# A change to a kernel

A Trainium2 kernel in raw Bass. Each change is traced through the code before it is run; then its result is given, and at the end why.

## The inputs

From the reference program:

~~~python
D_MODEL = 1024
BATCH = 1
SEQ = 512
DEPTH = 2
N_MIXERS = 2
N_A = (DEPTH + 1) // 2
N_B = DEPTH // 2
SSM_EXPAND = 2
D_INNER = SSM_EXPAND * D_MODEL
SSM_HEAD_DIM = 64
SSM_HEADS = D_INNER // SSM_HEAD_DIM
SSM_GROUPS = 8
SSM_HPG = SSM_HEADS // SSM_GROUPS
SSM_STATE = 128
CONV_K = 4
CONV_DIM = D_INNER + 2 * SSM_GROUPS * SSM_STATE
SSM_IN_DIM = D_INNER + CONV_DIM + SSM_HEADS
NORM_GROUP = D_INNER // SSM_GROUPS
CHUNK = 128
DT_MIN = 0.001
DT_MAX = 0.1
MLA_HEADS = 16
Q_LORA = 384
KV_LORA = 256
QK_NOPE = 64
QK_ROPE = 32
V_DIM = 64
QK_DIM = QK_NOPE + QK_ROPE
MLA_IN_DIM = Q_LORA + KV_LORA + QK_ROPE
ROPE_THETA = 10000.0
Q_BLOCK = 128
D_FF = 2816
EPS = 1e-6
DEPTH_2 = 1
HEAD_DIM = 64
BLOCK = 128
SWA_Q_HEADS = 8
SWA_KV_HEADS = 2
SWA_GROUP = SWA_Q_HEADS // SWA_KV_HEADS
WINDOW = 128
SWA_WIDTH = SWA_Q_HEADS * HEAD_DIM
KV_WIDTH = SWA_KV_HEADS * HEAD_DIM
LRU_WIDTH = D_MODEL // 4
LRU_BLOCKS = 8
LRU_BLOCK_W = LRU_WIDTH // LRU_BLOCKS
CONV_WIDTH = 4
LRU_C = 8.0
def setup_inputs(seed=0):
    out = dict(first_inputs(seed))
    for name, value in second_inputs(seed + 1).items():
        if name != "x":
            out[name + "_2"] = value
    return out
def setup_inputs(seed=0):
    import zlib
    import numpy as np
    out = dict(_drawn_inputs(seed))
    spreads = {}
    factors = {'mla_q_a_norm': 5.921,
     'mla_kv_a_norm': 3.462,
     'mla_q_norm': 5.507,
     'mla_k_norm': 5.454,
     'lru_ba_2': 64.0,
     'lru_bx_2': 50.66,
     'b_router_group_2': 18.292,
     'b_router_expert_2': 53.933,
     'norm_ffn_2': 2.84,
     'sinks_2': 3.836,
     'conv_b_2': 5.262}
    for name, (base, spread) in spreads.items():
        noise = np.random.default_rng([zlib.crc32(name.encode()), seed]).standard_normal(out[name].shape)
        drawn = base * np.exp(spread * noise) if base else spread * noise
        out[name] = jnp.asarray(drawn.astype(out[name].dtype))
    for name, factor in factors.items():
        out[name] = (out[name] * factor).astype(out[name].dtype)
    return out
~~~

## The kernel

This version passes the check below. Parts that the changes do not touch are left out, as marked.

~~~python
import concourse.bass as bass
import concourse.mybir as mybir
from concourse.alu_op_type import AluOpType as ALU
F32 = mybir.dt.float32
F32R = mybir.dt.float32r
I32 = mybir.dt.int32
ACT = mybir.ActivationFunctionType
AX = mybir.AxisListType.X
P = 128
T = 512
NT = T // P
D = 1024
KD = D // P
# ... lines 14 to 20 left out
CONV_TILES = CONV_DIM // P
# ... lines 22 to 30 left out
N_GROUPS, PER_GROUP, N_EXPERTS, D_EXPERT = 4, 4, 16, 256
NL = N_GROUPS + N_EXPERTS
LRU_C = 8.0
EXTRA = 7
BLOCKS = N_EXPERTS + EXTRA
# ... lines 36 to 43 left out
def span(n):
    return slice(n * P, (n + 1) * P)
def flat(t):
    return t.rearrange("p a b -> p (a b)")
SHARED = {}
for shared, names in (("lru scalar", ("w hi by scalar", "lru u", "lru gate a", "lru gate x", "lru a", "lru a2", "lru tanh", "root", "gelu")),
                      ("lru vector", ("lru margin", "lru conv", "log a", "gated x", "one less a2", "lru", "lam", "decay rate", "csp", "slopes")),
# ... lines 51 to 59 stand in the diff
                      ("head scalar", ("sq q", "sq k", "v stored", "rr log", "rr")),
                      ("head vector", ("sums", "normal")),
                      ("expert load 0", ("acs load 0",)),
                      ("expert load 1", ("acs load 1",)),
                      ("expert load 2", ("acs stored",)),
                      ("expert load 3", ("load first rows",)),
                      ("column", ("mod", "cols", "rounded", "end set", "decay set"))):
# ... lines 67 to 72 left out
        self.te, self.ve, self.ae, self.ge, self.se = nc.tensor, nc.vector, nc.scalar, nc.gpsimd, nc.sync
        self.base = (nc.sbuf_base + 63) // 64 * 64
# ... lines 75 to 82 left out
    def up(self, name, key, by=1):
        sem = self.sem(name)
        name, full = SHARED.get(name, name), name
        self.counts[name] += by
        self.seen[full, key] = self.counts[name]
        return sem, by
    def at(self, name, key):
        sem = self.sem(name)
        if self.values:
            return sem, self.values[name, key]
        return sem, 1
    def last(self, name):
        return self.sem(name), self.counts[SHARED.get(name, name)]
    def sb(self, name, shape, dt=F32):
        size = 4
        for n in shape[1:]:
            size *= n
        if size >= 1024:
            self.base = (self.base + 63) // 64 * 64
        self.n_names += 1
        t = self.nc.alloc_sbuf_tensor_at(f"{name}_{self.n_names}", list(shape), dt, offset=self.base)
        self.base += (size + 31) // 32 * 32
        assert self.base <= self.nc.sbuf_usable_end, (name, self.base)
        return t
    def sb_both(self, name, shape):
        at = self.base
        rounded = self.sb(name, shape, F32R)
        self.base = at
# ... lines 111 to 127 left out
        for half in range(2):
# ... lines 129 to 163 left out
    for stage, units in (("ffn00", ffn(0, 0)), ("ssm", ssm), ("ffn01", ffn(0, 1)), ("ffn10", ffn(1, 0)), ("mla", mla),
                         ("ffn11", ffn(1, 1)), ("mixer", mixer), ("moe", moe)):
# ... lines 166 to 176 left out
    ge = k.ge
# ... lines 178 to 181 left out
    ae = k.ae
    ae.wait_ge(*k.at(f"load {u % SLOTS}", u))
    ae.activation(k.w_hi[:, u % SLOTS, :], k.raw[:, u % SLOTS, :], ACT.Copy).then_inc(*k.up("w hi by scalar", u))
def split_vector(k, u):
    if u < len(k.units):
        k.ve.wait_ge(*k.at("w hi by scalar" if u in k.by_scalar else "w hi", u))
        k.ve.tensor_tensor(k.w_lo[:, u % SLOTS, :], k.raw[:, u % SLOTS, :], k.w_hi[:, u % SLOTS, :].bitcast(F32), ALU.subtract).then_inc(*k.up("split", u))
def block(k, u, b, bank, x, first, stop):
    te = k.te
    x_hi, x_lo = x
    hi, lo = k.w_hi[:, u % SLOTS, span(b)], k.w_lo[:, u % SLOTS, span(b)]
# ... lines 193 to 195 left out
def matmul_unit(k, u, banks, rhs, start=True, stop=True):
    te = k.te
    _, kt, mt = k.units[u]
    te.wait_ge(*k.at("split", u))
    for m, b in enumerate(banks):
        for n in range(kt):
            ins = block(k, u, n * mt + m, b, rhs(n), start and n == 0, stop and n == kt - 1)
# ... lines 203 to 214 stand in the diff
        if between:
            between(n)
SHIFTED = ("mixer", "moe")
def gain(k, stage, m):
    return k.col("norm_w", NORM_AT[stage] * KD + m)
def norm_tensor(k, stage):
    te = k.te
    te.wait_ge(*k.at("summed", (stage, KD - 1)))
# ... lines 223 to 225 left out
def inverse_rms_scalar(k, stage, n, bank):
    ae = k.ae
    ae.wait_ge(*k.at("ones read", stage))
    ae.activation(k.nr[:, :], k.bank[bank][:, :], ACT.Ln, bias=k.eps[:, 0:1], scale=1.0 / n).then_inc(*k.up("log", stage))
    ae.wait_ge(*k.last("log"))
    ae.activation(k.nr[:, :], k.nr[:, :], ACT.Exp, scale=-0.5).then_inc(*k.up("inverse rms", stage))
# ... lines 232 to 234 left out
    ve = k.ve
# ... lines 236 to 246 left out
def norm_scalar(k, stage, shift, between=None):
    ae = k.ae
# ... lines 249 to 258 left out
def residual_vector(k, tag, m, bank, gate, following=None, rows=None):
    ve = k.ve
# ... lines 261 to 269 left out
    ve = k.ve
# ... lines 271 to 276 left out
    ve.tensor_tensor(k.nacc[:, :], k.nacc[:, :], k.nsq[:, m % 2, :], ALU.add).then_inc(*k.up("summed", (following, m)))
def residual_scalar(k, tag, m, following):
    ae = k.ae
# ... lines 280 to 287 left out
    rows = [("norm_w", d["norm_w"].rearrange("a b (k p) -> (a b k) p", p=P), 48),
            ("ssm_conv_b", d["ssm_conv_b"].rearrange("a (k p) -> (a k) p", p=P), 32),
            ("ssm_norm_w", d["ssm_norm_w"].rearrange("a (k p) -> (a k) p", p=P), 16),
            ("q_a", d["mla_q_a_norm"].rearrange("a (k p) -> (a k) p", p=P), 3),
            ("kv_a", d["mla_kv_a_norm"].rearrange("a (k p) -> (a k) p", p=P), 2),
            ("norm_mix", d["norm_mix_2"].rearrange("a (k p) -> (a k) p", p=P), 8),
# ... lines 294 to 304 left out
    k.col_at, placed = {}, []
# ... lines 306 to 314 left out
    sb = k.sb
    k.bank = [k.nc.alloc_psum_tensor(f"bank{b}", [P, T], F32) for b in range(8)]
    k.x = sb("x", [P, KD, T])
    k.h_at = k.base
    k.h_hi = sb("h_hi", [P, KD, T], F32R)
    k.h_lo = sb("h_lo", [P, KD, T], F32R)
    k.h_end = k.base
    k.ring_at = k.base
# ... lines 323 to 331 left out
    k.ident = sb("ident", [P, P])
# ... lines 333 to 337 left out
    k.cols = sb("cols", [P, 3, P])
    k.eps = sb("eps", [P, 1])
# ... lines 340 to 351 left out
    k.base = k.stage_at
def setup_pool(k):
    ge = k.ge
# ... lines 355 to 362 left out
    ge.affine_select(out=k.ident[:, :], in_=k.ident[:, :], compare_op=ALU.not_equal, fill=1.0, base=0, pattern=[[-1, P]],
                     channel_multiplier=1).then_inc(*k.up("const", "ident"))
    ge.affine_select(out=k.causal01[:, :], in_=k.causal01[:, :], compare_op=ALU.is_ge, fill=0.0, base=0, pattern=[[1, P]],
                     channel_multiplier=-1).then_inc(*k.up("const", "causal01"))
    for n, sign in ((1, -1), (3, 1)):
        ge.affine_select(out=masks[:, span(n)], in_=masks[:, span(n)], compare_op=ALU.is_ge, fill=NEG, base=0, pattern=[[-sign, P]],
                         channel_multiplier=sign).then_inc(*k.up("const", "masks"))
    split_pool(k, 0, 2)
def setup_sync(k):
    for tt in range(NT):
        k.se.dma_start(k.xn[:, tt, :], k.d["x"][0, span(tt), :]).then_inc(*k.up("load x", tt, 16))
def setup_scalar(k, placed):
    ae = k.ae
    ae.wait_ge(*k.at("const", "table"))
    for t, r, n, ap in placed:
        first = (t, r) == (0, 0)
        ae.dma_start(k.table[r:r + n, t, :], ap).then_inc(*k.up("load first rows" if first else "load table", "all", 16))
# ... lines 380 to 388 stand in the diff
    ae.wait_ge(*k.at("cols", "eps"))
def column_scalar(k):
    ae = k.ae
    ae.wait_ge(*k.at("cols", "rest"))
    ae.activation(k.c_act[:, :], k.col("c", 0, KD), ACT.Silu).then_inc(*k.up("c act", "c"))
def small_loads(k):
    ae = k.ae
# ... lines 396 to 399 left out
def setup_tensor(k):
    te = k.te
    te.wait_ge(*k.at("load first rows", "all"))
    te.wait_ge(*k.at("const", "ident"))
    te.transpose(k.bank[7][:, 0:FIRST_ROWS], k.table[0:FIRST_ROWS, 0, :], k.ident[0:FIRST_ROWS, 0:FIRST_ROWS]).then_inc(*k.up("turned", "first rows"))
# ... lines 405 to 408 left out
    te = k.te
    if m >= 4:
        te.wait_ge(*k.at("x", ("setup", m - 4)))
    for tt in range(NT):
        ins = te.transpose(k.bank[3 + m % 4][:, span(tt)], k.xn[:, tt, span(m)], k.ident[:, :])
    ins.then_inc(*k.up("turned", ("x", m)))
def column_tensor(k):
    te = k.te
# ... lines 417 to 419 left out
        ins = te.transpose(k.bank[6][:, span(t)], k.table[:, t, :], k.ident[:, :])
    ins.then_inc(*k.up("turned", "table"))
def setup_vector(k):
    ve = k.ve
    masks = k.masks
    ve.memset(k.eps[:, :], EPS).then_inc(*k.up("cols", "eps"))
    ve.memset(k.nacc[:, :], 0.0).then_inc(*k.up("summed", "setup"))
    ve.wait_ge(*k.at("const", "masks"))
    ve.tensor_copy(k.ident_r[:, :], k.ident[:, :]).then_inc(*k.up("rounded", "ident"))
    ve.tensor_copy(k.ones_r[:, :], k.ones[:, :]).then_inc(*k.up("rounded", "ones"))
    ve.tensor_copy(k.causal_r[:, :], masks[:, 0:5 * P]).then_inc(*k.up("rounded", "masks"))
# ... lines 431 to 457 stand in the diff
    ve.tensor_copy(k.cols[:, 0, FIRST_ROWS:P], k.bank[6][:, FIRST_ROWS:P]).then_inc(*k.up("cols", "rest"))
    ve.tensor_copy(flat(k.cols[:, 1:3, :]), k.bank[6][:, P:3 * P]).then_inc(*k.up("cols", "rest"))
NEXT = {"setup": "ffn00", "ffn00": "ssm", "ssm": "ffn01", "ffn01": "ffn10", "ffn10": "mla", "mla": "ffn11", "ffn11": "mixer",
        "mixer": "moe"}
def ffn_tiles(k, with_mod):
    k.base = k.mod_end_at if with_mod else k.stage_at
# ... lines 464 to 479 left out
    u0 = k.unit_at[stage]
    split_pool(k, u0 + 2, u0 + 2 * HALF_UNITS + 2)
def ffn_tensor(k, stage):
    te = k.te
    for half in range(2):
        u0, down = ffn_units(k, stage, half)
# ... lines 486 to 525 left out
def ffn_scalar(k, stage, mod_tiles=None):
    ae = k.ae
    for half in range(2):
        u0, down = ffn_units(k, stage, half)
# ... lines 530 to 551 left out
def gate_hi_scalar(k, stage, half, j, down):
    ae = k.ae
# ... lines 554 to 556 left out
    ae.activation(k.g_hi[:, j, :], k.prod[:, :], ACT.Copy).then_inc(*k.up("g hi", (stage, half, j)))
def ffn_vector(k, stage, mod_tiles=None):
    ve = k.ve
    for half in range(2):
        u0, down = ffn_units(k, stage, half)
        for j in range(HALF_FF):
# ... lines 563 to 570 left out
            elif half == 0:
                ve.wait_ge(*k.at("inverse rms", stage))
            ve.wait_ge(*k.at("unit", u0 + 2 * j))
# ... lines 574 to 580 stand in the diff
        gate_lo_vector(k, stage, half, HALF_FF - 1)
        if mod_tiles:
# ... lines 583 to 592 left out
    ve = k.ve
# ... lines 594 to 599 left out
    ve = k.ve
# ... lines 601 to 605 left out
    k.base = k.stage_at
# ... lines 607 to 613 left out
    ae = k.ae
    if (tiles, j) != ((0, 1), 0):
        before = (tiles, j - 1) if j else ((tiles[0] - 2, tiles[1] - 2), HALF_FF)
# ... lines 617 to 622 left out
    ve = k.ve
# ... lines 624 to 630 left out
    te = k.te
    te.wait_ge(*k.at("mod added", ((6, 7), HALF_FF)))
    for n in range(first, last):
        ins = te.matmul(k.bank[7 if n < MOD_EARLY else 0][:, n:n + 1], k.mod_acc[:, span(n)], k.ones[:, 0:1], start=True, stop=True)
    ins.then_inc(*k.up("mod summed", last))
def mod_take_vector(k, first, last):
    ve = k.ve
# ... lines 638 to 640 left out
    ve = k.ve
# ... lines 642 to 649 left out
    te = k.te
# ... lines 651 to 654 left out
def projection_vector(k, tag, u0, gate, bank=lambda m: DOWN_BANKS[m % 2]):
# ... lines 656 to 664 left out
    ae = k.ae
# ... lines 666 to 668 left out
    ae.activation(e, e, ACT.Exp, scale=-1.0).then_inc(*k.up("softplus a", (key, 1)))
# ... lines 670 to 672 left out
    ve = k.ve
# ... lines 674 to 685 left out
    sb = k.sb
    k.base = k.stage_at
# ... lines 688 to 707 left out
    rows = lambda t: flat(t)[0:SSM_HEADS, :]
# ... lines 709 to 734 left out
        before = (g, c - 2) if c >= 2 else (g - 1, c + 2)
# ... lines 736 to 741 left out
    ge = k.ge
# ... lines 743 to 745 left out
    ge.affine_select(out=k.pick[:, :], in_=k.pick[:, :], compare_op=ALU.not_equal, fill=1.0, base=-(P - 1), pattern=[[0, P]],
                     channel_multiplier=1).then_inc(*k.up("pick", 1))
# ... lines 748 to 774 left out
    ge = k.ge
# ... lines 776 to 781 left out
    te = k.te
    u0 = k.unit_at["ssm"]
# ... lines 784 to 792 left out
        ins = te.transpose(k.bank[5][:, P + c * SSM_HEADS:P + (c + 1) * SSM_HEADS], k.acs_t[:, span(c)], k.ident[0:SSM_HEADS, 0:SSM_HEADS])
# ... lines 794 to 842 left out
    te = k.te
# ... lines 844 to 854 left out
        ins = block(k, u, n, SSM_OUT_BANKS[m], (k.y_hi[:, t, :], k.y_lo[:, t, :]), t == 0, t == 2 * KD - 1)
# ... lines 856 to 858 left out
    te = k.te
    grp = k.grp[:, g % 2]
    if g or c:
        before = (g, c - 1) if c else (g - 1, NT - 1)
# ... lines 863 to 873 left out
    te = k.te
# ... lines 875 to 885 left out
        ins = te.matmul(o, k.xdt[:, h, :], k.lt[:, h, :], start=c == 0, stop=True)
# ... lines 887 to 892 left out
    ae, d = k.ae, k.d
    u0 = k.unit_at["ssm"]
# ... lines 895 to 962 left out
    u0 = ssm_unit(k, GROUPS, 0)
# ... lines 964 to 966 left out
    ae = k.ae
# ... lines 968 to 970 left out
    ae = k.ae
# ... lines 972 to 976 left out
def ssm_take_scalar(k, g, n):
    ae = k.ae
# ... lines 979 to 981 left out
    else:
# ... lines 983 to 985 left out
        ae.activation(k.conv[:, n % 2, :], k.u[:, n % 2, CONV_K - 1:], ACT.Identity, bias=k.col("ssm_conv_b", tile),
                      scale=k.col("ssm_conv_w", CONV_TILES * 3 + tile)).then_inc(*k.up("conv tap", (g, n)))
def ssm_silu_scalar(k, g, n):
    ae = k.ae
# ... lines 990 to 997 left out
    ve = k.ve
    u0 = k.unit_at["ssm"]
# ... lines 1000 to 1006 left out
        rows = slice(e * HEAD_P, (e + 1) * HEAD_P)
# ... lines 1008 to 1043 left out
    u0 = ssm_unit(k, GROUPS, 0)
# ... lines 1045 to 1080 left out
    ve = k.ve
# ... lines 1082 to 1094 left out
    ve = k.ve
# ... lines 1096 to 1101 left out
        ins = ve.scalar_tensor_tensor(k.conv[:, b, :], k.u[:, b, i:i + T], k.col("ssm_conv_w", CONV_TILES * i + tile), k.conv[:, b, :], ALU.mult, ALU.add)
        ins.then_inc(*(k.up("conv", (g, n)) if i == CONV_K - 2 else k.up("conv step", (g, n, i))))
def ssm_seg_vector(k, g, c):
    ve = k.ve
# ... lines 1106 to 1113 left out
    ve = k.ve
# ... lines 1115 to 1133 left out
    ve = k.ve
# ... lines 1135 to 1144 left out
    ve = k.ve
# ... lines 1146 to 1154 left out
    ve = k.ve
# ... lines 1156 to 1159 left out
class RowAttention:
# ... lines 1161 to 1197 left out
    def scores_tensor(self, key, banks, q, kk, extra, before=None):
        k, te = self.k, self.k.te
# ... lines 1200 to 1209 left out
    def scores_vector(self, key, turn, banks, scale, sink=None):
        k, ve = self.k, self.k.ve
# ... lines 1212 to 1222 left out
    def weights_scalar(self, key, turn, banks, scale, sink=None, before=None, before_banks=3):
        k, ae = self.k, self.k.ae
# ... lines 1225 to 1227 left out
        for b, tiles in enumerate(self.score_banks()):
            for i, j, n, at in tiles:
                ae.activation(self.prob[:, turn, self.prob_at(i):self.prob_at(i) + n * P], k.bank[banks[b]][:, at:at + n * P], ACT.Exp, scale=scale,
                              bias=self.less[:, turn, i:i + 1], accum_out=self.total[:, turn, i:i + 1]).then_inc(*k.up("weights", (key, b)))
# ... lines 1232 to 1234 left out
        k, ve = self.k, self.k.ve
# ... lines 1236 to 1244 left out
        k, ge = self.k, self.k.ge
# ... lines 1246 to 1250 left out
        k, ve = self.k, self.k.ve
# ... lines 1252 to 1255 left out
    def turn_tensor(self, key, turn, b, bank, normal="normal weights"):
        k, te = self.k, self.k.te
        te.wait_ge(*k.at(normal, key))
        for j, i0, n, at in self.turn_banks()[b]:
# ... lines 1260 to 1267 left out
        k, ae = self.k, self.k.ae
# ... lines 1269 to 1271 left out
        k, ve = self.k, self.k.ve
# ... lines 1273 to 1276 left out
        k, te = self.k, self.k.te
# ... lines 1278 to 1527 left out
def mla_vector(k):
# ... lines 1529 to 1562 left out
    for h in range(MLA_HEADS + 1):
# ... lines 1564 to 1580 left out
        if h and h % 2 == 0:
            pair = h // 2 - 1
# ... lines 1583 to 1638 left out
def mla_normalise_vector(k, h):
    ve = k.ve
    by = lambda n, width: k.rr[:, n * NT:(n + 1) * NT].unsqueeze(2).broadcast_to([P, NT, width])
# ... lines 1642 to 1859 left out
def mixer_values_tensor(k, s):
# ... lines 1861 to 1864 left out
    pair = s // 2
# ... lines 1866 to 1951 left out
def mixer_step_scalar(k, s):
# ... lines 1953 to 1963 left out
    if s >= 2 and s % 2:
        pair = (s - 2) // 2
# ... lines 1966 to 2167 left out
def y_scale_vector(k, name):
    ve = k.ve
    k0, n = Y_PARTS[name]
    ve.wait_ge(*k.at("inverse rms", name))
# ... lines 2172 to 2177 left out
def y_lo_vector(k, m):
    k.ve.wait_ge(*k.at("y hi", m))
    k.ve.tensor_tensor(k.y_lo[:, m, :], k.nht[:, m % 2, :], k.y_hi[:, m, :].bitcast(F32), ALU.subtract).then_inc(*k.up("y lo", m))
EXTRAS_AT = [3 * n + 2 for n in range(EXTRA)]
PLACE_OF = [N_EXPERTS + EXTRAS_AT.index(b) if b in EXTRAS_AT else b - sum(e < b for e in EXTRAS_AT) for b in range(BLOCKS)]
UNITS_USED = [(0, i) for i in range(4)]
for _b in range(1, BLOCKS):
    UNITS_USED += [(_b, i) for i in range(4)] + [(_b - 1, 4), (_b - 1, 5)]
UNITS_USED += [(BLOCKS - 1, 4), (BLOCKS - 1, 5)]
# ... lines 2187 to 2192 stand in the diff
    k.e_lo, k.e_raw = k.sb_both("e_lo", [P, RING, UNIT])
    k.e_hi = sb("e_hi", [P, RING, UNIT], F32R)
    k.gate_row = sb("gate_row", [P, D])
    k.final_row = sb("final_row", [P, D])
# ... lines 2197 to 2219 left out
    k.over = sb("over", [P, BLOCKS + 1])
    k.list_i = sb("list_i", [P, BLOCKS + 1], I32)
    k.choice_i = sb("choice_i", [P, BLOCKS + 1], I32)
# ... lines 2223 to 2229 stand in the diff
    k.base = k.h_at
# ... lines 2231 to 2251 stand in the diff
    k.ht_lo = sb("ht_lo", [P, 2, 2 * P], F32R)
    k.ht_exact = sb("ht_exact", [P, 2, 2 * P])
# ... lines 2254 to 2257 left out
def moe_load(k, b, i, expert):
    se, d, n = k.se, k.d, TURN[b, i]
    if n >= RING:
        used, part = UNITS_USED[n - RING]
        se.wait_ge(*(k.at("gate up", (used, part // 2)) if part < 4 else k.at("expert down", (used, part))))
    raw = k.e_raw[:, n % RING, :]
    if i < 4:
        rows = d[("w_gate_2", "w_up_2")[i % 2]][0, expert, :, :].rearrange("o (p k) m -> p (o k) m", k=KD)[:, i // 2 * 4:i // 2 * 4 + 4, :]
        se.dma_start(raw.rearrange("p (k m) -> p k m", k=4), rows).then_inc(*k.up(f"expert load {n % RING}", (b, i), 16))
    else:
        se.dma_start(raw, d["w_down_2"][0, expert, (i - 4) * P:(i - 3) * P, :].rearrange("o p m -> p (o m)")).then_inc(*k.up(f"expert load {n % RING}", (b, i), 16))
def moe_sync(k):
# ... lines 2270 to 2272 left out
    expert = {b: slice(PLACE_OF[b], PLACE_OF[b] + 1) for b in range(BLOCKS) if b not in EXTRAS_AT}
# ... lines 2274 to 2294 left out
def moe_split_scalar(k, b, i):
    ae, n = k.ae, TURN[b, i]
    ae.wait_ge(*k.at(f"expert load {n % RING}", (b, i)))
    ae.activation(k.e_hi[:, n % RING, :], k.e_raw[:, n % RING, :], ACT.Copy).then_inc(*k.up("expert hi by scalar", (b, i)))
def moe_split_vector(k, b, i):
    if b in EXTRAS_AT:
        return
    ve, n = k.ve, TURN[b, i]
    ve.wait_ge(*k.at("expert hi by scalar" if n < 4 else "expert hi", (b, i)))
    ve.tensor_tensor(k.e_lo[:, n % RING, :], k.e_raw[:, n % RING, :], k.e_hi[:, n % RING, :].bitcast(F32), ALU.subtract).then_inc(*k.up("expert lo", (b, i)))
def moe_pool(k):
# ... lines 2306 to 2313 left out
    for m in range(KD):
        ge.tensor_scalar(k.gate_diag[:, m, :], k.ident[:, :], k.mod[:, 40 + m:41 + m], None, ALU.mult).then_inc(*k.up("diagonal", m))
    ge.wait_ge(*k.at("h turned", (NT - 1, 1)))
    ge.memset(k.rows[:, :, :], 0.0).then_inc(*k.up("rows set", 0))
    ge.wait_ge(*k.at("placed", "rows"))
# ... lines 2319 to 2322 left out
    ge.wait_ge(*k.at("expert lo", (0, 3)))
    for n in range(4, RING):
        moe_split_pool(k, *UNITS_USED[n])
    for n in range(RING, len(UNITS_USED)):
# ... lines 2327 to 2329 left out
        moe_split_pool(k, b, i)
        if i == 5:
# ... lines 2332 to 2341 stand in the diff
        k.ge.indirect_dma_start(k.rows_out[:, :], bass.IndirectOffsetOnAxis(k.choice_i[:, PLACE_OF[b]:PLACE_OF[b] + 1], 0), k.yo[:, b % 2, :], None,
                                bounds_check=2 * T - 1, oob_is_err=False).then_inc(*k.up(f"rows stored {b % 2}", b, 16))
def moe_rows_pool(k, b):
    if b < BLOCKS:
# ... lines 2346 to 2384 left out
def moe_down_tensor(k, b):
# ... lines 2386 to 2392 stand in the diff
            n = TURN[b, 4 + m] % RING
            if half == 0:
                te.wait_ge(*unit_ready(k, b, 4 + m))
            if b in EXTRAS_AT:
                ins = te.matmul(out, k.ht_exact[:, b % 2, span(m)], k.e_raw[:, n, cols], start=m == 0, stop=m == 1)
# ... lines 2398 to 2402 left out
            if half or m:
                ins.then_inc(*k.up("expert down", (b, 4 + m) if half else (b, "half")))
def moe_tensor(k):
    te, u0 = k.te, k.unit_at["moe"]
    norm_tensor(k, "moe")
    te.wait_ge(*k.at("split", u0))
# ... lines 2409 to 2414 left out
    moe_turn_h_tensor(k, 0, 0)
    te.wait_ge(*k.at("logits", "moe"))
    for tt in range(NT):
        ins = te.transpose(k.bank[0][:, tt * NL:(tt + 1) * NL], k.logits_t[:, span(tt)], k.ident[0:NL, 0:NL])
    ins.then_inc(*k.up("turned", "logits"))
# ... lines 2420 to 2425 stand in the diff
    te.matmul(bank[:, 0:NT * N_EXPERTS], k.causal01_r[:, :], flat(k.both[:, :, :]), start=True, stop=False)
    for tt in range(NT - 1):
        te.matmul(bank[:, (tt + 1) * N_EXPERTS:NT * N_EXPERTS].rearrange("p (a b) -> p a b", b=N_EXPERTS), k.ones_r[:, :],
                  k.both[:, tt, :].unsqueeze(1).broadcast_to([P, NT - 1 - tt, N_EXPERTS]), start=False, stop=tt == NT - 2)
# ... lines 2430 to 2440 stand in the diff
        ins = te.matmul(k.bank[HIDDEN_BANK][:, 0:BLOCKS + 1], k.row_one[:, n, :], k.block_token[:, n, :], start=n == 0, stop=n == 2 * NT - 1)
# ... lines 2442 to 2458 stand in the diff
        moe_gate_up_tensor(k, b)
        if b + 1 < BLOCKS:
# ... lines 2461 to 2466 stand in the diff
        for m in range(2):
# ... lines 2468 to 2473 stand in the diff
        te.wait_ge(*k.at("route", "logits"))
    if (i, half) == (NT - 1, 1):
        te.wait_ge(*k.at("h natural", (0, 0)))
    for m in range(4 * half, 4 * half + 4):
        out = k.bank[NATURAL_BANKS[half][i]][:, span(m % 4)]
# ... lines 2479 to 2489 stand in the diff
        ae.wait_ge(*k.at("rows turned", (b, j)))
        rows = k.xt_exact if b in EXTRAS_AT else k.xt_hi
        ae.activation(rows[:, 4 * j:4 * j + 4, :], k.bank[TURNED_BANKS[j]][:, :].rearrange("p (a b) -> p a b", a=4), ACT.Copy).then_inc(*k.up("rows hi", (b, j)))
def moe_out_scalar(k, b):
# ... lines 2494 to 2496 left out
    for half in range(2):
        ae.wait_ge(*k.at("expert down", (b, 5) if half else (b, "half")))
        if b == 0 and half == 0:
            ae.wait_ge(*k.at("placed", "weights"))
        ae.activation(k.yo[:, b % 2, half * T:(half + 1) * T], k.bank[OUT_BANKS[half]][:, :], ACT.Copy, scale=k.slot_weight[:, PLACE_OF[b]:PLACE_OF[b] + 1]).then_inc(*k.up("expert out", (b, half)))
def moe_scalar(k):
# ... lines 2503 to 2506 left out
    ae.dma_start(k.final_row[:, :], d["norm_final_2"].partition_broadcast(P)).then_inc(*k.up("load final", "all", 16))
# ... lines 2508 to 2511 left out
    for i in range(NT):
        tt = natural_tile(k, i)
        moe_natural_scalar(k, i, 1)
        ae.wait_ge(*k.at("h natural", (i, 1)))
        ae.dma_start(k.rows_in[span(tt), :], k.h_rows[:, tt, :]).then_inc(*k.up("h stored", "all", 16))
        if i == 0:
            moe_split_scalar(k, 0, 1)
    for name in ("group", "expert"):
# ... lines 2520 to 2534 stand in the diff
        if b:
            ae.wait_ge(*k.at("expert prod", b - 1))
        ae.activation(k.eact[:, :], k.bank[UP_GATE_BANKS[b % 2]][:, 0:D_EXPERT], ACT.Silu).then_inc(*k.up("expert act", b))
        if b + 1 < BLOCKS:
# ... lines 2539 to 2541 left out
        ae.wait_ge(*k.at("hidden turned", b))
        hidden = k.ht_exact if b in EXTRAS_AT else k.ht_hi
        ae.activation(hidden[:, b % 2, :], k.bank[HIDDEN_BANK][:, 0:2 * P], ACT.Copy).then_inc(*k.up("hidden hi", b))
    moe_out_scalar(k, BLOCKS - 1)
# ... lines 2546 to 2554 stand in the diff
    tt = natural_tile(k, i)
# ... lines 2556 to 2558 left out
    dealt = k.h_rows[:, tt, :].rearrange("p (k m a) -> p m k a", k=KD, m=KD)[:, half * 4:half * 4 + 4]
# ... lines 2560 to 2570 stand in the diff
    ve = k.ve
    shape = [P, NT, 4]
# ... lines 2573 to 2632 left out
def overflow_vector(k):
    ve = k.ve
    ends = k.more[:, 1, :]
    wide_more = [P, EXTRA, N_EXPERTS]
    ve.tensor_tensor(k.extra_of[:, :, :], ends.unsqueeze(1).broadcast_to(wide_more), k.extra[:, :].unsqueeze(2).broadcast_to(wide_more), ALU.is_le).then_inc(*k.up("overflow", "passed"))
    ve.wait_ge(*k.last("overflow"))
    ve.tensor_reduce(k.more[:, 3, 0:EXTRA], k.extra_of[:, :, :], AX, ALU.add).then_inc(*k.up("overflow", "sum"))
    ve.wait_ge(*k.last("overflow"))
    ve.tensor_scalar(k.more[:, 3, 0:EXTRA], k.more[:, 3, 0:EXTRA], float(N_EXPERTS - 1), None, ALU.min).then_inc(*k.up("overflow", "least"))
    ve.wait_ge(*k.last("overflow"))
    ve.tensor_copy(k.extra_i[:, :], k.more[:, 3, 0:EXTRA]).then_inc(*k.up("overflow", "experts"))
def lists_vector(k):
    ve = k.ve
    row_shape, block_shape = [P, NT * 2, P], [P, NT * 2, BLOCKS + 1]
    ve.wait_ge(*k.at("const", "token"))
    ve.wait_ge(*k.last("slots"))
    ve.tensor_scalar(k.in_block_i[:, :], k.slot_i[:, :], P - 1, None, ALU.bitwise_and).then_inc(*k.up("placed", "in block i"))
    ve.tensor_scalar(k.block_i[:, :], k.slot_i[:, :], 7, None, ALU.logical_shift_right).then_inc(*k.up("placed", "block i"))
    ve.wait_ge(*k.last("placed"))
# ... lines 2652 to 2658 stand in the diff
    ve.tensor_tensor(k.block_token[:, :, :], k.block_one[:, :, :], flat(k.token[:, :, :]).unsqueeze(2).broadcast_to(block_shape),
                     ALU.mult).then_inc(*k.up("placed", "block token"))
    for half in range(2):
# ... lines 2662 to 2667 stand in the diff
    ve.wait_ge(*k.last("placed"))
    ve.scalar_tensor_tensor(k.list_i[:, :], place, 2.0 * T, k.over[:, :], ALU.add, ALU.add).then_inc(*k.up("placed", "rows"))
    ve.tensor_scalar(k.choice_i[:, :], place, 2.0 * T, None, ALU.add).then_inc(*k.up("placed", "choices"))
def slot_weights_vector(k):
# ... lines 2672 to 2675 left out
    ve.tensor_copy(hi, k.weight[:, :, :]).then_inc(*k.up("placed", "weight hi"))
    ve.wait_ge(*k.last("placed"))
    ve.tensor_tensor(lo, k.weight[:, :, :], hi.bitcast(F32), ALU.subtract).then_inc(*k.up("placed", "weight lo"))
    ve.wait_ge(*k.last("placed"))
    for part in range(2):
        ve.tensor_tensor(by_tile(k.block_weight[:, :, part, :]), by_tile(k.block_one[:, :, :]),
                         k.weight_parts[:, part, :, :].bitcast(F32).rearrange("p c t -> p t c").unsqueeze(3).broadcast_to([P, NT, 2, BLOCKS + 1]),
                         ALU.mult).then_inc(*k.up("placed", "block weight"))
def take_weights_vector(k):
    ve = k.ve
    hi, lo = (k.bank[SPARE_BANK][:, part * (BLOCKS + 1):(part + 1) * (BLOCKS + 1)] for part in range(2))
    ve.wait_ge(*k.at("listed", "weights"))
    ve.tensor_copy(k.slot_weight[:, :], hi).then_inc(*k.up("placed", "weights hi"))
    ve.wait_ge(*k.last("placed"))
    ve.tensor_tensor(k.slot_weight[:, :], k.slot_weight[:, :], lo, ALU.add).then_inc(*k.up("placed", "weights"))
# ... lines 2691 to 2714 left out
def moe_rows_lo_vector(k, b):
    ve = k.ve
    if b in EXTRAS_AT:
        return
    for j in range(2):
        ve.wait_ge(*k.at("rows hi", (b, j)))
        ve.tensor_tensor(k.xt_lo[:, 4 * j:4 * j + 4, :], k.bank[TURNED_BANKS[j]][:, :].rearrange("p (a b) -> p a b", a=4),
                         k.xt_hi[:, 4 * j:4 * j + 4, :].bitcast(F32), ALU.subtract).then_inc(*k.up("rows lo", (b, j)))
def moe_vector(k):
# ... lines 2724 to 2735 left out
    choice_less_vector(k)
# ... lines 2737 to 2749 stand in the diff
                moe_split_vector(k, b + 1, i)
        ve.wait_ge(*k.at("expert act", b))
# ... lines 2752 to 2757 stand in the diff
        if b not in EXTRAS_AT:
            ve.wait_ge(*k.at("hidden hi", b))
# ... lines 2760 to 2780 stand in the diff
    plan(k)
    setup_tiles(k)
    placed = tables(k)
    setup_sync(k)
    setup_pool(k)
    setup_scalar(k, placed)
# ... lines 2787 to 2852 left out
~~~

## The check

Each version is built for the chip and then run in the instruction-level simulator with its race detector on. The run must end, and the outputs must be finite and agree with the reference within bounds. A version can fail by a data race, a semaphore race, a deadlock, NaN or inf, wrong values, a read of memory that it has not written, or a refusal by the build. The simulator fills memory that was never written with NaN and refuses most reads of bytes that still belong to an earlier tile. The race detector takes semaphore waits and drains, with what follows from them, as order. Queue order serves between TensorE's matmuls and transposes, except in the row-tile case below; on another engine it does not order a compute instruction's write after an earlier compute instruction's read, whatever the distance. It also counts as data races, when nothing orders them, two engines on one PSUM bank and 32-partition quadrant, reads included; two matmuls from different row tiles of one tiling mode into one bank and quadrant; and two Pool instructions in which different Q7 cores both read or both write the same 16 partitions, the cores being counted from each operand's start partition. A wait on an engine's compute instruction covers its earlier compute instructions. Most reads of SBUF or PSUM bytes last written under another tensor's name are refused, padding included.

## Change 1, to the kernel above

~~~diff
--- before.py
+++ after.py
@@ -51,9 +51,9 @@
                       ("logs", ("softplus a", "log")),
                       ("set", ("const", "gates set", "window set", "pick", "rotate")),
                       ("lists", ("angle", "logits")),
-                      ("expert tensor", ("h turned", "ranked", "listed", "x turned", "gate row", "rows turned", "gate up", "hidden turned", "expert down")),
-                      ("expert scalar", ("expert hi by scalar", "h natural", "x natural", "expert act", "rows hi", "hidden hi", "expert out", "gate natural", "combined a", "y square",
-                                         "y log", "y rms")),
+                      ("expert tensor", ("h turned", "ranked", "listed", "y summed", "gate row", "rows turned", "gate up", "hidden turned", "expert down")),
+                      ("expert scalar", ("expert hi by scalar", "h natural", "expert act", "rows hi", "hidden hi", "expert out", "gate natural", "combined a", "y square",
+                                         "y eps", "y log", "y rms")),
                       ("expert vector", ("route", "slots", "overflow", "choice", "placed", "gate diag", "expert lo", "expert prod", "rows lo", "hidden lo", "combined",
                                          "y sum", "y final")),
                       ("row scores", ("top", "less", "sum")),
@@ -203,12 +203,12 @@
     ins.then_inc(*k.up("unit", u))
 def first_units(k, stage, us, banks, between=None):
     te = k.te
-    for u in us:
-        te.wait_ge(*k.at("split", u))
     for n in range(KD):
         te.wait_ge(*k.at("h hi", (stage, n)))
         te.wait_ge(*k.at("h lo", (stage, n)))
         for u, b in zip(us, banks):
+            if n == 0:
+                te.wait_ge(*k.at("split", u))
             ins = block(k, u, n, b, k.h(n), n == 0, n == KD - 1)
             if n == KD - 1:
                 ins.then_inc(*k.up("unit", u))
@@ -380,9 +380,10 @@
     exp_tables(k)
     ae.wait_ge(*k.at("cols", "first"))
     for m in range(KD):
+        ae.wait_ge(*k.at("turned", ("x", m)))
+        ae.activation(k.h_hi[:, m, :], k.bank[3 + m % 4][:, :], ACT.Copy, scale=gain(k, "ffn00", m)).then_inc(*k.up("h hi", ("ffn00", m)))
+    for m in range(KD):
         ae.wait_ge(*k.at("x", ("setup", m)))
-        ae.activation(k.h_hi[:, m, :], k.x[:, m, :], ACT.Copy, scale=gain(k, "ffn00", m)).then_inc(*k.up("h hi", ("ffn00", m)))
-    for m in range(KD):
         if m >= 2:
             ae.wait_ge(*k.at("summed", ("ffn00", m - 2)))
         ae.activation(k.nsq[:, m % 2, :], k.x[:, m, :], ACT.Square).then_inc(*k.up("square", ("ffn00", m)))
@@ -431,27 +432,24 @@
     ve.wait_ge(*k.at("turned", "first rows"))
     ve.tensor_copy(k.cols[:, 0, 0:FIRST_ROWS], k.bank[7][:, 0:FIRST_ROWS]).then_inc(*k.up("cols", "first"))
     ve.wait_ge(*k.last("cols"))
-    for m in range(KD + 1):
-        if m == 0:
-            setup_take_vector(k, 0)
-        if m + 1 < KD:
-            setup_take_vector(k, m + 1)
+    for m in range(KD):
+        ve.wait_ge(*k.at("h hi", ("ffn00", m)))
+        ve.scalar_tensor_tensor(k.h_lo[:, m, :], k.bank[3 + m % 4][:, :], gain(k, "ffn00", m), k.h_hi[:, m, :].bitcast(F32), ALU.mult,
+                                ALU.subtract).then_inc(*k.up("h lo", ("ffn00", m)))
         if m < 2:
             split_vector(k, m)
-        if m < KD:
-            ve.wait_ge(*k.at("h hi", ("ffn00", m)))
-            ve.scalar_tensor_tensor(k.h_lo[:, m, :], k.x[:, m, :], gain(k, "ffn00", m), k.h_hi[:, m, :].bitcast(F32), ALU.mult,
-                                    ALU.subtract).then_inc(*k.up("h lo", ("ffn00", m)))
+        if m:
+            setup_take_vector(k, m - 1)
+    setup_take_vector(k, KD - 1)
     split_vector(k, 2)
+    split_vector(k, 3)
     for m in range(KD):
         ve.wait_ge(*k.at("square", ("ffn00", m)))
         ve.wait_ge(*k.last("summed"))
         ve.tensor_tensor(k.nacc[:, :], k.nacc[:, :], k.nsq[:, m % 2, :], ALU.add).then_inc(*k.up("summed", ("ffn00", m)))
 def setup_take_vector(k, m):
     ve = k.ve
-    ve.wait_ge(*k.at("turned", ("x", m)))
     ve.tensor_copy(k.x[:, m, :], k.bank[3 + m % 4][:, :]).then_inc(*k.up("x", ("setup", m)))
-    ve.wait_ge(*k.last("x"))
 def column_vector(k):
     ve = k.ve
     ve.wait_ge(*k.at("turned", "table"))
@@ -574,7 +572,8 @@
             if half or j:
                 ve.wait_ge(*k.last("prod"))
             ve.tensor_tensor(k.act[:, :], k.bank[GATE_BANKS[j % 2]][:, :], k.nr[:, :], ALU.mult).then_inc(*k.up("scaled gate", (stage, half, j)))
-            split_vector(k, u0 + 2 * j + 3)
+            if (stage, half, j) != ("ffn00", 0, 0):
+                split_vector(k, u0 + 2 * j + 3)
             if mod_tiles:
                 mod_add(k, mod_tiles[half], j, half)
         gate_prod_vector(k, stage, half, HALF_FF - 1, u0)
@@ -2187,6 +2186,7 @@
 TURN = {unit: n for n, unit in enumerate(UNITS_USED)}
 TURNED_BANKS, UP_GATE_BANKS, HIDDEN_BANK, OUT_BANKS, SPARE_BANK = (0, 1), (2, 3), 4, (5, 6), 7
 NATURAL_BANKS = (3, 4, 5, 6), (1, 2, 0, 3)
+LAST_BANKS = ((0, 1), (2, 3), (HIDDEN_BANK, SPARE_BANK), OUT_BANKS)
 def moe_tiles(k):
     sb = k.sb
     k.base = k.stage_at
@@ -2223,7 +2223,7 @@
     k.slot_weight = sb("slot_weight", [P, BLOCKS + 1])
     k.weight = sb("weight", [P, 2, NT])
     k.weight_parts = sb("weight_parts", [P, 2, 2, NT], F32R)
-    k.y_ss = sb("y_ss", [P, NT])
+    k.y_ss = sb("y_ss", [P, 2, NT])
     k.y_rr = sb("y_rr", [P, NT])
     k.base = k.stage_at
     k.picked = sb("picked", [P, NT * 2, D])
@@ -2231,21 +2231,18 @@
     k.rows = sb("rows", [P, 3, D])
     k.xt_hi = sb("xt_hi", [P, KD, P], F32R)
     k.xt_lo = sb("xt_lo", [P, KD, P], F32R)
-    yo_at = k.base
     k.yo = sb("yo", [P, 2, D])
     k.xt_exact = sb("xt_exact", [P, KD, P])
     assert k.base <= k.h_end
-    k.base = yo_at
+    k.base = k.ring_at
+    k.h_rows = sb("h_rows", [P, NT, D])
     k.row_one = sb("row_one", [P, NT * 2, P], F32R)
     k.block_one = sb("block_one", [P, NT * 2, BLOCKS + 1])
     k.block_token = sb("block_token", [P, NT * 2, BLOCKS + 1], F32R)
     k.block_weight = sb("block_weight", [P, NT * 2, 2, BLOCKS + 1], F32R)
-    k.base = k.ring_at
-    k.h_rows = sb("h_rows", [P, NT, D])
-    k.x_rows = sb("x_rows", [P, NT, D])
-    k.base -= 2 * D * 4
+    k.base = k.ring_at + (NT + 2) * D * 4
     k.causal01_r = sb("causal01_r", [P, P], F32R)
-    k.base += (D - P) * 4
+    k.base = k.ring_at + (NT + 3) * D * 4
     k.gate_diag = sb("gate_diag", [P, KD, P])
     k.base = k.norm_at
     k.ht_hi = sb("ht_hi", [P, 2, 2 * P], F32R)
@@ -2332,10 +2329,6 @@
             moe_store_pool(k, b - 2)
     for b in (BLOCKS - 2, BLOCKS - 1):
         moe_store_pool(k, b)
-    for tt in range(NT):
-        a, b = k.picked[:, 2 * tt, :], k.picked[:, 2 * tt + 1, :]
-        ge.wait_ge(*k.at(f"picked {tt}", 0))
-        ge.tensor_tensor(a, a, b, ALU.add).then_inc(*k.up("pair", tt))
 def moe_store_pool(k, b):
     if b >= 0:
         k.ge.wait_ge(*k.at("expert out", (b, 1)))
@@ -2386,7 +2379,7 @@
     te = k.te
     te.wait_ge(*hidden_ready(k, b))
     for half in range(2):
-        te.wait_ge(*(k.at("expert out", (b - 1, half)) if b else k.at("x natural", 2 * NT - 2 + half)))
+        te.wait_ge(*(k.at("expert out", (b - 1, half)) if b else k.at("gate natural", half)))
         out = k.bank[OUT_BANKS[half]][:, :]
         cols = slice(half * T, (half + 1) * T)
         for m in range(2):
@@ -2420,6 +2413,7 @@
     for i in range(1, NT):
         moe_turn_h_tensor(k, i, 0)
     moe_turn_h_tensor(k, 0, 1)
+    moe_turn_h_tensor(k, 1, 1)
     te.wait_ge(*k.at("const", "causal r"))
     te.wait_ge(*k.at("route", "both"))
     bank = k.bank[SPARE_BANK]
@@ -2430,11 +2424,9 @@
     for tt in range(NT):
         ins = te.matmul(bank[:, NT * N_EXPERTS:(NT + 1) * N_EXPERTS], k.ones_r[:, :], k.both[:, tt, :], start=tt == 0, stop=tt == NT - 1)
     ins.then_inc(*k.up("ranked", 0))
-    for i in range(1, NT):
+    for i in range(2, NT):
         moe_turn_h_tensor(k, i, 1)
-    for n in range(6):
-        te.wait_ge(*(k.at("x natural", n - 2) if n >= 2 else k.at("h natural", (2 + n, 0))))
-        moe_turn_x_tensor(k, n)
+    te.wait_ge(*k.at("h natural", (1, 0)))
     te.wait_ge(*k.at("placed", "block token"))
     for n in range(2 * NT):
         te.wait_ge(*k.at("placed", ("row one", n // NT)))
@@ -2442,17 +2434,10 @@
     ins.then_inc(*k.up("listed", "rows"))
     for half in range(2):
         te.wait_ge(*k.at("diagonal", 4 * half + 3))
-        te.wait_ge(*k.at("x natural", 4 + half))
+        te.wait_ge(*k.at("h natural", (2 + half, 0)))
         for m in range(4):
             ins = te.matmul(k.bank[OUT_BANKS[half]][:, span(m)], k.ones[:, :], k.gate_diag[:, 4 * half + m, :], start=True, stop=True)
         ins.then_inc(*k.up("gate row", half))
-    te.wait_ge(*k.at("placed", "block weight"))
-    for n in range(2 * NT):
-        ins = te.matmul(bank[:, 0:2 * (BLOCKS + 1)], k.row_one[:, n, :], flat(k.block_weight[:, n, :, :]), start=n == 0, stop=n == 2 * NT - 1)
-    ins.then_inc(*k.up("listed", "weights"))
-    for n in range(6, 2 * NT):
-        te.wait_ge(*k.at("gate natural", n - 6))
-        moe_turn_x_tensor(k, n)
     te.wait_ge(*k.at("h natural", (NT - 1, 1)))
     moe_turn_rows_tensor(k, 0)
     for b in range(BLOCKS):
@@ -2461,6 +2446,11 @@
             moe_turn_rows_tensor(k, b + 1)
         if b:
             moe_down_tensor(k, b - 1)
+        else:
+            te.wait_ge(*k.at("placed", "block weight"))
+            for n in range(2 * NT):
+                ins = te.matmul(bank[:, 0:2 * (BLOCKS + 1)], k.row_one[:, n, :], flat(k.block_weight[:, n, :, :]), start=n == 0, stop=n == 2 * NT - 1)
+            ins.then_inc(*k.up("listed", "weights"))
         te.wait_ge(*k.at("expert prod", b))
         if b:
             te.wait_ge(*hidden_ready(k, b - 1))
@@ -2468,6 +2458,13 @@
             ins = te.transpose(k.bank[HIDDEN_BANK][:, span(m)], k.hid[:, span(m)], k.ident[:, :])
         ins.then_inc(*k.up("hidden turned", b))
     moe_down_tensor(k, BLOCKS - 1)
+    for tt in range(NT):
+        moe_turn_x_tensor(k, tt)
+    for tt in range(NT):
+        te.wait_ge(*k.at("combined", (tt, "gate")))
+        for half in range(2):
+            ins = te.matmul(k.bank[LAST_BANKS[tt][half]][:, :], k.ident[:, :], k.picked[:, 2 * tt, half * T:(half + 1) * T], start=False, stop=True)
+        ins.then_inc(*k.up("y summed", tt))
 def moe_turn_h_tensor(k, i, half):
     te, tt = k.te, natural_tile(k, i)
     if (i, half) == (2, 1):
@@ -2479,11 +2476,13 @@
         te.matmul(out, k.h_hi[:, m, span(tt)], k.ident_r[:, :], start=True, stop=False)
         ins = te.matmul(out, k.h_lo[:, m, span(tt)], k.ident_r[:, :], start=False, stop=True)
     ins.then_inc(*k.up("h turned", (i, half)))
-def moe_turn_x_tensor(k, n):
+def moe_turn_x_tensor(k, tt):
     te = k.te
-    for m in range(n % 2 * 4, n % 2 * 4 + 4):
-        ins = te.transpose(k.bank[OUT_BANKS[n % 2]][:, span(m % 4)], k.x[:, m, span(n // 2)], k.ident[:, :])
-    ins.then_inc(*k.up("x turned", n))
+    for half in range(2):
+        if tt == NT - 1:
+            te.wait_ge(*k.at("expert out", (BLOCKS - 1, half)))
+        for m in range(4 * half, 4 * half + 4):
+            te.matmul(k.bank[LAST_BANKS[tt][half]][:, span(m % 4)], k.x[:, m, span(tt)], k.ident[:, :], start=m % 4 == 0, stop=False)
 def moe_rows_hi_scalar(k, b):
     ae = k.ae
     for j in range(2):
@@ -2520,15 +2519,11 @@
         ae.wait_ge(*k.at("choice", (name, "less top")))
         ae.activation(k.e4[:, :, :] if name == "expert" else k.w4[:, :, :], k.e4[:, :, :] if name == "expert" else k.w4[:, :, :], ACT.Exp).then_inc(*k.up("route exp", name))
     ae.preload_act_table(ACT.Silu)
-    for n in range(6):
-        moe_x_scalar(k, n)
-        if n == 2 or n == 4:
-            moe_split_scalar(k, 0, 1 + n // 2)
+    moe_split_scalar(k, 0, 2)
+    moe_split_scalar(k, 0, 3)
     for half in range(2):
         ae.wait_ge(*k.at("gate row", half))
         ae.copy(k.gate_row[:, half * T:(half + 1) * T], k.bank[OUT_BANKS[half]][:, :]).then_inc(*k.up("gate natural", half))
-    for n in range(6, 2 * NT):
-        moe_x_scalar(k, n)
     moe_rows_hi_scalar(k, 0)
     for b in range(BLOCKS):
         ae.wait_ge(*k.at("gate up", (b, 1)))
@@ -2546,9 +2541,6 @@
     exp_tables(k)
     for tt in range(NT):
         moe_last_scalar(k, tt)
-def moe_x_scalar(k, n):
-    k.ae.wait_ge(*k.at("x turned", n))
-    k.ae.copy(k.x_rows[:, n // 2, n % 2 * T:(n % 2 + 1) * T], k.bank[OUT_BANKS[n % 2]][:, :]).then_inc(*k.up("x natural", n))
 def natural_tile(k, i):
     return (k.unit_at["moe"] + 1 + i) % NT
 def moe_natural_scalar(k, i, half):
@@ -2560,11 +2552,15 @@
     k.ae.copy(dealt, k.bank[NATURAL_BANKS[half][i]][:, :].rearrange("p (m a k) -> p m k a", m=4, k=KD)).then_inc(*k.up("h natural", (i, half)))
 def moe_last_scalar(k, tt):
     ae = k.ae
-    a, b = k.picked[:, 2 * tt, :], k.picked[:, 2 * tt + 1, :]
-    ae.wait_ge(*k.at("combined", (tt, "x")))
-    ae.activation(b, a, ACT.Square, accum_out=k.y_ss[:, tt:tt + 1]).then_inc(*k.up("y square", tt))
-    ae.wait_ge(*k.at("y square", tt))
-    ae.activation(k.y_rr[:, tt:tt + 1], k.y_ss[:, tt:tt + 1], ACT.Ln, bias=k.eps[:, 0:1], scale=1.0 / D).then_inc(*k.up("y log", tt))
+    b = k.picked[:, 2 * tt + 1, :]
+    ae.wait_ge(*k.at("y summed", tt))
+    for half in range(2):
+        ae.activation(b[:, half * T:(half + 1) * T], k.bank[LAST_BANKS[tt][half]][:, :], ACT.Square, scale=D ** -0.5,
+                      accum_out=k.y_ss[:, half, tt:tt + 1]).then_inc(*k.up("y square", (tt, half)))
+    ae.wait_ge(*k.at("y square", (tt, 0)))
+    ae.activation(k.y_ss[:, 0, tt:tt + 1], k.y_ss[:, 0, tt:tt + 1], ACT.Identity, bias=k.eps[:, 0:1]).then_inc(*k.up("y eps", tt))
+    ae.wait_ge(*k.at("y eps", tt))
+    ae.activation(k.y_rr[:, tt:tt + 1], k.y_ss[:, 1, tt:tt + 1], ACT.Ln, bias=k.y_ss[:, 0, tt:tt + 1]).then_inc(*k.up("y log", tt))
     ae.wait_ge(*k.at("y log", tt))
     ae.activation(k.y_rr[:, tt:tt + 1], k.y_rr[:, tt:tt + 1], ACT.Exp, scale=-0.5).then_inc(*k.up("y rms", tt))
 def route_top_vector(k, name, out, x, top):
@@ -2652,7 +2648,6 @@
     ve.tensor_copy(k.block_f[:, :], k.block_i[:, :]).then_inc(*k.up("placed", "block"))
     ve.tensor_copy(k.in_block[:, :], k.in_block_i[:, :]).then_inc(*k.up("placed", "in block"))
     ve.wait_ge(*k.last("placed"))
-    ve.wait_ge(*k.at("h turned", (NT - 1, 1)))
     ve.tensor_tensor(k.block_one[:, :, :], k.each_row[:, 0:BLOCKS + 1].unsqueeze(1).broadcast_to(block_shape),
                      k.block_f[:, :].unsqueeze(2).broadcast_to(block_shape), ALU.is_equal).then_inc(*k.up("placed", "block one"))
     ve.wait_ge(*k.last("placed"))
@@ -2662,6 +2657,7 @@
         part = slice(half * NT, (half + 1) * NT)
         ve.tensor_tensor(k.row_one[:, part, :], k.each_row[:, :].unsqueeze(1).broadcast_to([P, NT, P]),
                          k.in_block[:, part].unsqueeze(2).broadcast_to([P, NT, P]), ALU.is_equal).then_inc(*k.up("placed", ("row one", half)))
+    overflow_vector(k)
     ve.wait_ge(*k.at("listed", "rows"))
     place = k.bank[HIDDEN_BANK][:, 0:BLOCKS + 1]
     ve.tensor_scalar(k.over[:, :], place, -float(T), -float(T), ALU.is_ge, ALU.mult).then_inc(*k.up("placed", "over"))
@@ -2737,13 +2733,11 @@
     moe_split_vector(k, 0, 0)
     slots_vector(k)
     lists_vector(k)
+    for i in range(1, 4):
+        moe_split_vector(k, 0, i)
+    moe_rows_lo_vector(k, 0)
     choice_vector(k)
     slot_weights_vector(k)
-    for i in range(1, 4):
-        moe_split_vector(k, 0, i)
-    overflow_vector(k)
-    take_weights_vector(k)
-    moe_rows_lo_vector(k, 0)
     for b in range(BLOCKS):
         if b + 1 < BLOCKS:
             for i in range(4):
@@ -2752,6 +2746,8 @@
         if b:
             ve.wait_ge(*k.at("hidden turned", b - 1))
         ve.tensor_tensor(k.hid[:, :], k.eact[:, :], k.bank[UP_GATE_BANKS[b % 2]][:, D_EXPERT:2 * D_EXPERT], ALU.mult).then_inc(*k.up("expert prod", b))
+        if b == 0:
+            take_weights_vector(k)
         if b + 1 < BLOCKS:
             moe_rows_lo_vector(k, b + 1)
         moe_split_vector(k, b, 4)
@@ -2760,21 +2756,23 @@
             ve.tensor_tensor(k.ht_lo[:, b % 2, :], k.bank[HIDDEN_BANK][:, 0:2 * P], k.ht_hi[:, b % 2, :].bitcast(F32), ALU.subtract).then_inc(*k.up("hidden lo", b))
         moe_split_vector(k, b, 5)
     ve.wait_ge(*k.at("load final", "all"))
+    ve.wait_ge(*k.at("gate natural", 1))
     for tt in range(NT):
-        a = k.picked[:, 2 * tt, :]
-        ve.wait_ge(*k.at("pair", tt))
-        ve.wait_ge(*k.at("gate natural", 1))
+        a, b = k.picked[:, 2 * tt, :], k.picked[:, 2 * tt + 1, :]
+        ve.wait_ge(*k.at(f"picked {tt}", 0))
+        ve.tensor_tensor(a, a, b, ALU.add).then_inc(*k.up("combined", (tt, "pair")))
+        ve.wait_ge(*k.last("combined"))
         ve.tensor_tensor(a, a, k.gate_row[:, :], ALU.mult).then_inc(*k.up("combined", (tt, "gate")))
-        ve.wait_ge(*k.last("combined"))
-        ve.tensor_tensor(a, a, k.x_rows[:, tt, :], ALU.add).then_inc(*k.up("combined", (tt, "x")))
         if tt:
             moe_last_vector(k, tt - 1)
     moe_last_vector(k, NT - 1)
 def moe_last_vector(k, tt):
     ve = k.ve
-    a, b = k.picked[:, 2 * tt, :], k.picked[:, 2 * tt + 1, :]
     ve.wait_ge(*k.at("y rms", tt))
-    ve.scalar_tensor_tensor(b, a, k.y_rr[:, tt:tt + 1], k.final_row[:, :], ALU.mult, ALU.mult).then_inc(*k.up("y final", tt))
+    for half in range(2):
+        cols = slice(half * T, (half + 1) * T)
+        ve.scalar_tensor_tensor(k.picked[:, 2 * tt + 1, cols], k.bank[LAST_BANKS[tt][half]][:, :], k.y_rr[:, tt:tt + 1], k.final_row[:, cols], ALU.mult,
+                                ALU.mult).then_inc(*k.up("y final", tt))
 def build(nc, ins, out, values):
     k = Kernel(nc, ins, out, values)
     k.before = {following: stage for stage, following in NEXT.items()}
~~~

### Trace

1. Hunks in order.
 - SHARED: "y summed" replaces "x turned", "x natural" goes, "y eps" is added.
 - `first_units`: each split wait moves to n == 0.
 - `setup_scalar` and `setup_vector`: h_hi and h_lo come straight from PSUM banks 3 to 6, `setup_take_vector` trails by one, and split 3 moves in.
 - `ffn_vector`: skips that split once.
 - `LAST_BANKS` is new; y_ss becomes [P,2,NT].
 - `moe_tiles`: row_one, block_one, block_token and block_weight move from yo to ring_at + 16 KiB; x_rows goes.
 - Pool pair add removed; `moe_down_tensor` waits on "gate natural".
 - `moe_tensor`: h turn (1,1) earlier, "listed weights" later, final sum on TensorE.
 - `moe_scalar` and `moe_last_scalar`: x copies go, two-half sum of squares.
 - Vector: overflow, splits, rows lo and weights reordered; last combine rewritten.

2. Semaphores. "y summed" is raised only by `te`, "y eps" only by `ae`, and "combined" and "y final" only by `ve`, so each shared counter keeps one engine. No printed line still names "pair", "x turned" or "x natural". "y final" is raised twice per tt; `seen` keeps the second count, so a wait on tt needs both halves.

3. Setup banks. Can ScalarE and VectorE meet on one bank? m=0: ACT waits turned x0 and reads bank 3; `ve` waits "h hi" 0, then reads bank 3. m=1: `ve` waits "h hi" 1, reads bank 4, then take 0 reads bank 3. ACT returns to bank 3 only for m=4, after transpose 4, which waits `k.at("x", ("setup", m - 4))`, that is take 0. Take 0 follows h_lo 0 on the same engine, so the wait covers both, and h_lo 0 had waited for the ACT read.
 m=7 uses bank 6 and needs take 3, issued in trip 4, which needs only "h hi" 4. Take 7 follows the loop. No cycle and no shared bank.

4. Setup operands. The h_lo instruction has one PSUM tensor, an SBUF pointer scalar and an SBUF tensor. The Trainium skill (PSUM page) allows VectorE one PSUM tensor input, so it is legal. The value is still x·gain − h_hi. The dropped wait on x: h_lo no longer reads x; ACT's Square waits "x" m, and `ve` waits all eight squares before anything later, so x is visible to it as well.

5. Does `first_units` now start too early? Unit 0 starts after split 0 and h_lo 0 instead of after every split. Its banks are passed in at a left-out call. If banks 3 to 6 were among them and us held only units 0 and 1, the old order would have clashed with takes 3 to 7 as well. Whether us ever holds unit 2 is not printed. `norm_tensor` waits "summed" 7, which lies after take 7, and unit 2 waits split 2, also after take 7. Nothing printed shows a conflict.
 `column_tensor` also takes bank 6, with its wait left out; a wait on the last x or anything after it covers the new readers.

6. Split 3 in setup. It waits w hi 3. Pool makes units from `u0 + 2` in `split_pool(k, u0 + 2, ...)`, independent of `ve`'s later sums. `natural_tile` turns modulo NT by unit, and the old h_rows and x_rows layout has 4 KiB tiles, which suggests four slots; even with three, unit 0 needs only the splits and h lo values already issued. "w hi by scalar" shares its semaphore with lru names, so a ScalarE split in ffn00 is unlikely. `ffn_vector` skips exactly ("ffn00", 0, 0), whose index is 3, so there is neither a double in-place subtract nor a missing one.

7. MoE layout in bytes from ring_at: h_rows ends at 16384; row_one 4096 gives 20480; block_one 768 gives 21248; block_token 768 gives 22016; block_weight 1536 gives 23552. causal01_r is at 24576, as before (32768 − 8192). gate_diag is at 28672, as before (24576 + 512 + 3584). No overlap. y_ss still occupies one 32-byte step.
 Who used those ring bytes? Weight units up to the router's. `ve` reaches `lists_vector` only after the routing chain: the router matmul waited for its split, then logits, their transpose, and the rank matmul on them. That orders earlier matmul, Pool and VectorE accesses. The removed wait on "h turned" (3,1) guarded the yo bytes inside the h region, which these tiles left; xt_lo still waits "rows hi".

8. h turn (1,1) writes bank 2 without "route both". TensorE already waits "logits", which follows the norm and router bank reads. (2,1) keeps its wait on "route" for bank 0, and (3,1) keeps "h natural" (0,0) for bank 3. "listed rows" in bank 4 waits "h natural" (1,0); gate rows in 5 and 6 wait "h natural" (2,0) and (3,0); `moe_down_tensor(0)` waits "gate natural" per half. Closed.

9. `overflow_vector` earlier. k.more comes from slots, and `ve.wait_ge(*k.last("slots"))` reads the shared count, so all prior expert-vector writes are complete. The writer of k.extra is left out, so its order is not checkable; it is compared like the setup constants that `lists_vector` uses after its "const" wait.

10. Deadlock around block 0. `ve`: placed rows, splits 1 to 3, rows lo 0, choice, block weight, loop. ACT: "less top" waits, splits 2 and 3, gate natural, rows hi 0. Does ACT need `choice_vector`, now behind rows lo 0? `choice_less_vector` stands earlier and by its name raises "less top"; its body is not printed. TensorE: gate up 0, rows 1, "listed weights" (waits block weight, before the `ve` loop), then waits expert prod 0. `ve` issues prod 0 first and then waits "listed weights". ACT's expert out 0 waits "weights", raised directly after. No cycle. Bank 7's ranks were read by `ve` before block weight, so the rewrite is ordered.

11. Final banks. After down 22: banks 0 and 1 were read for rows 22, before gate up 22. Banks 2 and 3 were read by expert act and prod; TensorE waited prod 22, and prod waited act 22. Bank 4 was read for hidden 22, which is not an extra (extras are 2, 5, ..., 20), and `hidden_ready` precedes the down matmul. Bank 7 was read by `take_weights_vector` long before prod 22. Banks 5 and 6 wait "expert out" (22, half) when tt == 3. All ordered.

12. Accumulation. m=0: `start=m % 4 == 0` clears the bank's bits and writes columns 0 to 127; m=1 to 3 without start meet clear bits on fresh columns and overwrite. The Trainium skill's PSUM page names this idiom as working for disjoint columns. The ident matmul then covers all 512 columns with bits set and adds. m=4 begins the second bank. lhsT = x gives xᵀ, lhsT = ident gives picked; both operands are F32. x is allocated before h_at, and no printed moe base reaches it, so its late read finds it intact.

13. Last stage. `ve`: pair, wait, gate, raised; TensorE waits "gate"; ACT waits "y summed" and overwrites b, after `ve`'s read of b through that chain. Square with scale D^-0.5 gives two sums already divided by D. Identity waits (tt,0) and adds eps; Ln waits "y eps", which covers the earlier (tt,1). So rr = (mean + eps)^-0.5, unchanged. `ve` waits "y rms" before reading the bank and overwriting b: WAW and bank order both hold. tt=0: y final 0 follows gate 1; tt=3 is closed by the call after the loop.

14. Weighing. No fault follows from the printed lines. The riskiest new access is the late sum into LAST_BANKS, closed by the prod 22, hidden and expert-out waits and by the start on m % 4 == 0. What remains open lies in left-out lines: first-unit banks, k.extra, and the writer of "less top". The forecast is that the version passes.

Verdict before the run: it passes the check (chance of passing: 85 in 100).

### Result

The version passed the check. It also gave the right result on a Trainium2 chip.

## Why change 1 passed

A near version failed with a data race:

~~~text
PsumBankConflict: PSUM bank conflict (core 0): PE WRITE(bank4) and the earlier Activation READ(bank4) both use PSUM bank 4, partitions 0-31, and nothing orders them: the earlier instruction is Activation instruction #1072 and engine PE is only synchronized with Activation instructions through #1071.
Prior Instruction I-24154 : ACT TensorCopy wait:S[expert_tensor]>=2 out=[dt.float32@h_rows_172_21831_set+2048:[[4096, 128], [16, 4], [128, 8], [1, 16]]] in=[dt.float32@bank4_set:[[512, 128], [128, 4], [1, 8], [8, 16]]]  update:S[expert_scalar]++1
[cut]
~~~

From that version to this one:

~~~diff
--- before.py
+++ after.py
@@ -2427,4 +2427,5 @@
     for i in range(2, NT):
         moe_turn_h_tensor(k, i, 1)
+    te.wait_ge(*k.at("h natural", (1, 0)))
     te.wait_ge(*k.at("placed", "block token"))
     for n in range(2 * NT):
@@ -2482,5 +2483,5 @@
             te.wait_ge(*k.at("expert out", (BLOCKS - 1, half)))
         for m in range(4 * half, 4 * half + 4):
-            te.matmul(k.bank[LAST_BANKS[tt][half]][:, span(m % 4)], k.x[:, m, span(tt)], k.ident[:, :], start=True, stop=False)
+            te.matmul(k.bank[LAST_BANKS[tt][half]][:, span(m % 4)], k.x[:, m, span(tt)], k.ident[:, :], start=m % 4 == 0, stop=False)
 def moe_rows_hi_scalar(k, b):
     ae = k.ae
~~~

The tightest place is bank 4. `moe_turn_h_tensor(k, 1, 0)` fills it, since `NATURAL_BANKS[0][1]` is 4, ScalarE copies it into `h_rows`, and the "listed rows" matmul then rewrites it as `HIDDEN_BANK`.

Before the change, TensorE waited `k.at("h natural", (2 + n, 0))` inside the x-transpose loop. These copies come later on ScalarE, so the wait covered copy (1,0). The change deletes that loop, and `te.wait_ge(*k.at("h natural", (1, 0)))` restores the order.

The near version lacks that line. Its message names the pair: a ScalarE read of bank4 into `h_rows`, itself waiting `S[expert_tensor]>=2` (the second h turn), against a TensorE write, with PE synchronized one instruction short, through #1071. The rule, two engines on one bank and quadrant unordered, comes from the check and the PSUM page. The page also reports the error on the chip.

The other differing line, `start=m % 4 == 0`, is not in the message. By the PSUM page, `start=True` on every block would clear the whole bank's bits each time. After the fourth block only columns 384 to 511 would be set, so the closing `k.ident` matmul would overwrite x in columns 0 to 383. That failure was not run; the race came first.

The trace in hindsight. Step 8 decided it: bank 4 waits "h natural" (1,0), the line whose absence produced the near version's race. Step 12 closed the other differing line by the PSUM page's rule on clearing bits. The byte totals recount: 23552 stays under 24576, and gate_diag begins at 28672. Step 6's four slots was a guess. Steps 5, 9, 10 and 11 leaned in part on left-out lines: the first-unit banks, the writer of `k.extra`, "less top", and `hidden_ready`. The pass shows none of these breaks this version in the simulator; the chip's right result is separate evidence.

To carry over. When a removed TensorE loop contained waits, find which engine's earlier bank reads those waits also covered, and check that the next matmul into each such bank still waits for them. When several matmuls fill one bank on the same quadrants, and all their columns are accumulated onto only after the last of them, only the first may clear its bits.
